# A change to a kernel

A Trainium2 kernel in Tile for eight cores. Each change is traced through the code before it is run; then its result is given, and at the end why.

## The inputs

From the reference program:

~~~python
D_MODEL = 1024
BATCH = 1
SEQ = 256
DEPTH = 2
HEAD_DIM = 64
D_MIX = D_MODEL
NSA_HEADS = (D_MIX // 2) // HEAD_DIM
NSA_KV_HEADS = 2
NSA_GROUP = NSA_HEADS // NSA_KV_HEADS
CMP_LEN = 32
CMP_STRIDE = 16
CMP_HIDDEN = 256
SLC_BLOCK = 64
SLC_TOPK = 16
WINDOW = 512
WIN_BLOCK = 128
SEL_QBLOCK = 64
N_BRANCH = 3
CONV_CH = D_MIX // 4
CONV_K = 31
RET_HEADS = (D_MIX // 4) // HEAD_DIM
RET_CHUNK = 128
ROPE_BASE = 10000.0
D_FF = ((8 * D_MODEL // 3 + 255) // 256) * 256
N_EXPERTS = 8
TOP_K = 2
MOE_BLOCK = 256
NSA_Q_W = NSA_HEADS * HEAD_DIM
NSA_KV_W = NSA_KV_HEADS * HEAD_DIM
NSA_GATE_W = NSA_HEADS * N_BRANCH
RET_W = RET_HEADS * HEAD_DIM
IN_SPLITS = (NSA_Q_W, NSA_KV_W, NSA_KV_W, NSA_KV_W, NSA_KV_W, NSA_KV_W, NSA_KV_W, NSA_GATE_W, 2 * CONV_CH, RET_W, RET_W, RET_W, RET_W)
D_IN = NSA_Q_W + 6 * NSA_KV_W + NSA_GATE_W + 2 * CONV_CH + 4 * RET_W
NEG_INF = -1e30
FORCE_SCORE = 1e9
EPS = 1e-6
kernel_name = 'hybrid_nsa_conformer_retention_moe'
def setup_float32(seed: int = 0) -> dict:
    key = jax.random.key(0)
    ks = jax.random.split(key, 20)
    L = DEPTH
    ND = (DEPTH + 1) // 2
    NM = DEPTH // 2
    nrm = lambda k, shape, s: jax.random.normal(k, shape, jnp.float32) * s
    return {
        'x': nrm(ks[0], (BATCH, SEQ, D_MODEL), 1.0),
        'ln_attn': 1.0 + nrm(ks[1], (L, D_MODEL), 0.1),
        'w_in': nrm(ks[2], (L, D_MODEL, D_IN), D_MODEL ** -0.5),
        'cmp_pe': nrm(ks[3], (L, 2, CMP_LEN, HEAD_DIM), 0.1),
        'cmp_w1': nrm(ks[4], (L, 2, CMP_LEN * HEAD_DIM, CMP_HIDDEN), (CMP_LEN * HEAD_DIM) ** -0.5),
        'cmp_w2': nrm(ks[5], (L, 2, CMP_HIDDEN, HEAD_DIM), CMP_HIDDEN ** -0.5),
        'conv_w': nrm(ks[6], (L, CONV_K, CONV_CH), CONV_K ** -0.5),
        'conv_b': nrm(ks[7], (L, CONV_CH), 0.02),
        'conv_ln_g': 1.0 + nrm(ks[8], (L, CONV_CH), 0.1),
        'conv_ln_b': nrm(ks[9], (L, CONV_CH), 0.02),
        'conv_pw': nrm(ks[10], (L, CONV_CH, CONV_CH), CONV_CH ** -0.5),
        'ret_gn': 1.0 + nrm(ks[11], (L, RET_W), 0.1),
        'w_out': nrm(ks[12], (L, D_MIX, D_MODEL), D_MIX ** -0.5),
        'ln_ffn': 1.0 + nrm(ks[13], (L, D_MODEL), 0.1),
        'ffn_w13': nrm(ks[14], (ND, D_MODEL, 2 * D_FF), D_MODEL ** -0.5),
        'ffn_w2': nrm(ks[15], (ND, D_FF, D_MODEL), D_FF ** -0.5),
        'router': nrm(ks[16], (NM, D_MODEL, N_EXPERTS), D_MODEL ** -0.5),
        'moe_w13': nrm(ks[17], (NM, N_EXPERTS, D_MODEL, 2 * D_FF), D_MODEL ** -0.5),
        'moe_w2': nrm(ks[18], (NM, N_EXPERTS, D_FF, D_MODEL), D_FF ** -0.5),
        'ln_final': 1.0 + nrm(ks[19], (D_MODEL,), 0.1),
    }
def setup_float32(seed=0):
    import zlib
    import numpy as np
    out = dict(_drawn_inputs(seed))
    spreads = {}
    factors = {'conv_ln_b': 3.084}
    for name, (base, spread) in spreads.items():
        noise = np.random.default_rng([zlib.crc32(name.encode()), seed]).standard_normal(out[name].shape)
        drawn = base * np.exp(spread * noise) if base else spread * noise
        out[name] = __import__('jax').numpy.asarray(drawn.astype(out[name].dtype))
    for name, factor in factors.items():
        out[name] = (out[name] * factor).astype(out[name].dtype)
    return out
def setup_inputs():
    return {k: jnp.asarray(v).astype(jnp.bfloat16) for k, v in setup_float32(0).items()}
~~~

## The kernel

This version passes the check below. Parts that the changes do not touch are left out, as marked.

~~~python
import numpy as np
import ml_dtypes
import concourse.bass as bass
from concourse import mybir
BF = mybir.dt.bfloat16
F32 = mybir.dt.float32
F16 = mybir.dt.float16
U32 = mybir.dt.uint32
I32 = mybir.dt.int32
A = mybir.AluOpType
AF = mybir.ActivationFunctionType
X = mybir.AxisListType.X
G8 = [list(range(8))]
ALL8 = ("core_a", "core_b", "hbm")
N1 = 96
N2 = 80
def input_shard_spec():
    return {
        "moe_w13": (None, ALL8, None, None),
        "moe_w2": (None, ALL8, None, None),
        "ffn_w2": (None, ALL8, None),
    }
def _tables():
# ... lines 24 to 41 left out
    rope = np.concatenate([np.tile(co, (4, 1)), np.concatenate([si, -si, si, -si], axis=0)], axis=1).astype(np.float16)
# ... lines 43 to 53 left out
def kernel(tc, ins, outs):
# ... lines 55 to 67 left out
    with tc.sbuf_pool(name="const", bufs=1) as cpool, \
# ... lines 69 to 73 left out
        def psum(shape, name):
            return pp.tile(shape, F32, name=name, tag="ps")
        dma = nc.sync.dma_start
        dma2 = nc.gpsimd.dma_start
        mm = nc.tensor.matmul
        V = nc.vector
        S = nc.scalar
        def act(out, in_, func, **kw):
            return nc.scalar.activation(out=out, in_=in_, func=func, **kw)
        nc.scalar.preload_act_table_set("natural_log_exp_and_others")
        ones_b = cpool.tile([128, 128], BF, name="ones_b")
        V.memset(ones_b[:], 1.0)
        ones_f = cpool.tile([128, 128], F32, name="ones_f")
        V.memset(ones_f[:], 1.0)
        ones_m = cpool.tile([128, 128], BF, name="ones_m")
        V.memset(ones_m[:], 1.0 / 256)
        epsn = cpool.tile([128, 2], F32, name="epsn")
        V.memset(epsn[:, 0:1], 1e-6)
        V.memset(epsn[:, 1:2], 1e-5)
        wz = cpool.tile([128, 512], F16, name="wz")
        V.memset(wz[:], 0.0)
        xf = opool.tile([128, 2, 1024], BF, name="xf", offset=33344)
        for a in range(2):
            dma(out=xf[:, a, :], in_=ins["x"][0, 128 * a:128 * a + 128, :])
        cb = cpool.tile([128, 833], BF, name="cb")
        dma(out=cb[:], in_=cb_d[:, :])
        xs = cpool.tile([32, 1024], BF, name="xs")
        dma(out=xs[:], in_=ins["x"][0, bass.ds(pid * 32, 32), :])
        rows = cpool.tile([104, 128], BF, name="rows")
        dma(out=rows[0:16, :], in_=ins["ln_attn"].rearrange("l (k p) -> (l k) p", p=128))
        dma(out=rows[40:104, :], in_=ins["cmp_pe"].rearrange("l v (j r) d -> (l v j) (r d)", r=2))
        dma2(out=rows[16:32, :], in_=ins["ln_ffn"].rearrange("l (k p) -> (l k) p", p=128))
        dma2(out=rows[32:40, :], in_=ins["ln_final"].rearrange("(k p) -> k p", p=128))
        crows = cpool.tile([8, 128], BF, name="crows")
# ... lines 108 to 113 left out
        ident_b = cb[:, 0:128]
        causal_b = cb[:, 128:256]
# ... lines 116 to 120 left out
        valid = cb[:, 832:833]
        gates = []
        cws = {}
        def after(inst):
            gates.append(inst)
        def bulk(out, in_):
            i = dma(out=out, in_=in_)
            if gates:
                tc.add_manual_dep(i.ins, gates[-1].ins.name,
                                  mybir.DependencyInfo(mybir.DependencyClass.Sync, mybir.DependencyReason.DATA),
                                  reason="keep bulk loads out of the exchanges' way")
            return i
        def load_win(l):
            w = opool.tile([128, 8, 739], BF, name=f"win{l}", offset=(17408, 61440)[l])
# ... lines 135 to 141 left out
            def more(n):
                for c0, m, d0 in todo[:n]:
                    bulk(out=w[:, :, d0:d0 + m], in_=s[:, :, bass.ds(c0, m)])
                del todo[:n]
                return w
            return more
        def load_cmp(l, part=(0, 1)):
            if l not in cws:
                cws[l] = (opool.tile([128, 2, 16, 64], BF, name=f"cw1_{l}", offset=(29248, 73280)[l]),
                          wpool.tile([64, 2, 64], BF, name=f"cw2_{l}"))
            w, w2 = cws[l]
            for v in part:
                bulk(out=w[:, v], in_=ins["cmp_w1"][l, v].rearrange("(j p) h -> p j h", p=128)[:, :, bass.ds(sub * 64, 64)])
                bulk(out=w2[:, v], in_=ins["cmp_w2"][l, v, bass.ds(sub * 64, 64), :])
            return w, w2
        def load_post(l):
            wo = opool.tile([96, 8, 1024], BF, name=f"wo{l}", offset=(45056, 17408)[l])
            wob = opool.tile([128, 2, 1024], BF, name=f"wob{l}", offset=(38016, 33792)[l])
            bulk(out=wob[:], in_=ins["w_out"][l, 512:768, :].rearrange("(m p) n -> p m n", p=128))
            bulk(out=wo[0:64], in_=ins["w_out"][l, 0:512, :].rearrange("(r p) n -> p r n", p=64))
            bulk(out=wo[64:96], in_=ins["w_out"][l, 768:1024, :].rearrange("(r p) n -> p r n", p=32))
            return wo, wob
# ... lines 164 to 167 left out
        rope = cpool.tile([128, 2, 256], F16, name="rope")
        dma(out=rope[:].rearrange("p a t -> p (a t)"), in_=rp_d[:, :])
        pc = cpool.tile([128, 392], F16, name="pc")
        dma(out=pc[:], in_=pc_d[bass.ds(pid, 1), :, :].rearrange("a p n -> (a p) n"))
        onehot = pc[:, 384:392]
        cwr = cpool.tile([64, 32], BF, name="cwr")
        gnb = cpool.tile([128, 2, 32], BF, name="gnb")
# ... lines 175 to 178 left out
        pwn = cpool.tile([128, 2, 2, 256], BF, name="pwn")
        dma2(out=pwn[:], in_=ins["conv_pw"].rearrange("l (j p) n -> p l j n", p=128))
        rt = cpool.tile([128, 8, 8], BF, name="rt")
        dma2(out=rt[:], in_=ins["router"][0].rearrange("(k p) e -> p k e", p=128))
        def load_ffn():
            fw = opool.tile([128, 8 * 704 + 3 * 1024], BF, name="fw", offset=0)
            fw13 = fw[:, 0:5632].rearrange("p (k n) -> p k n", k=8)
            fw2 = fw[:, 5632:8704].rearrange("p (m n) -> p m n", m=3)
            s13 = ins["ffn_w13"][0].rearrange("(k p) n -> p k n", p=128)
            for b in range(2):
                bulk(out=fw13[:, :, 352 * b:352 * b + 352], in_=s13[:, :, bass.ds(2816 * b + pid * 352, 352)])
            return fw13, fw2
        def load_ffn2(fw2):
            bulk(out=fw2[:, 0:2, :], in_=ins["ffn_w2"][0, 0:256, :].rearrange("(m p) n -> p m n", p=128))
            bulk(out=fw2[0:96, 2, :], in_=ins["ffn_w2"][0, 256:352, :])
# ... lines 194 to 196 left out
        def load_ew13(n):
            for h in range(half[0], half[0] + n):
                j, b = h // 2, h % 2
                if b == 1:
                    bulk(out=ew13[j][:, 1], in_=e13[:, :, 2816 + 256 * j:2816 + 256 * j + 256])
                    continue
                if j < 7:
                    t = wpool.tile([128, 2, 8, 256], BF, name=f"ew13_{j}")
                else:
                    t = opool.tile([128, 2, 8, 256], BF, name=f"ew13_{j}", offset=45056 + 8192 * (j - 7))
                bulk(out=t[:, 0], in_=e13[:, :, 256 * j:256 * j + 256])
                ew13.append(t)
            half[0] += n
        e2 = ins["moe_w2"][0, 0].rearrange("(m p) n -> p m n", p=128)
        ew2 = []
        def load_ew2():
            for u in range(2):
                t = opool.tile([128, 22, 512], BF, name=f"ew2_{u}", offset=22528 * u)
                for m in range(0, 22, 4):
                    n = min(4, 22 - m)
                    bulk(out=t[:, m:m + n, :], in_=e2[:, m:m + n, 512 * u:512 * u + 512])
                ew2.append(t)
        ident = cpool.tile([128, 128], F16, name="ident")
        V.tensor_copy(ident[:], ident_b)
        xT = apool.tile([128, 8, 32], F32, name="xT0", tag="xA")
# ... lines 222 to 226 left out
        colT = cpool.tile([128, 104], F32, name="colT")
# ... lines 228 to 230 left out
        peT = cpool.tile([128, 64], BF, name="peT")
        V.tensor_copy(peT[:], colT[:, 40:104])
        pwr = cpool.tile([128, 2, 2, 256], BF, name="pwr")
        lt = {}
        def conv_consts():
            rt32 = cpool.tile([128, 8, 8], F32, name="rt32")
            nc.gpsimd.tensor_copy(rt32[:], rt[:])
            cwT = cpool.tile([128, 18], F32, name="cwT")
# ... lines 239 to 246 left out
            ccol = cpool.tile([128, 2, 8], F32, name="ccol")
# ... lines 248 to 252 left out
            for l in range(2):
                t = cpool.tile([128, 8, 32], BF, name=f"wd{l}")
# ... lines 255 to 258 left out
        def pw_consts():
            selm = cpool.tile([128, 2, 64], BF, name="selm")
            V.tensor_copy(selm[:].rearrange("p m (r q) -> p m r q", r=4), ident_b.rearrange("p (r m q) -> p m r q", m=2, q=16))
            for l in range(2):
                p = psum([128, 2, 256], "p_pwr")
                for m in range(2):
                    for j in range(2):
                        mm(p[64 * j:64 * j + 64, m, :], lhsT=selm[:, m, :], rhs=pwn[:, l, j, :], start=True, stop=True)
                S.copy(out=pwr[:, l], in_=p[:])
        def rstd_of(out, in_, scale, eps_col, tmp):
            act(tmp, in_, AF.Ln, scale=scale, bias=eps_col)
            act(out, tmp, AF.Exp, scale=-0.5)
        def sync_dep(later, earlier):
            tc.add_manual_dep(later.ins, earlier.ins.name,
                              mybir.DependencyInfo(mybir.DependencyClass.Sync, mybir.DependencyReason.DATA),
                              reason="placed behind it")
        def behind(later, earlier):
            tc.add_manual_dep(later.ins, earlier.ins.name,
                              mybir.DependencyInfo(mybir.DependencyClass.NoSync, mybir.DependencyReason.DATA),
                              reason="order on one engine")
        def warm(after_i, n):
            p = psum([128, 512], "p_warm")
            for _ in range(n):
                sync_dep(mm(p[:], lhsT=ident[:], rhs=wz[:], start=True, stop=True), after_i)
        def tables(name, after_i):
            sync_dep(nc.scalar.preload_act_table_set(name), after_i)
        hl = []
        def norm(xT, gcol, name, want32=False):
            sq = tpool.tile([128, 8, 32], BF, name="sq")
            act(sq[:], xT[:], AF.Square)
            xg = tpool.tile([128, 8, 32], F32, name="xg")
# ... lines 290 to 294 left out
            r = tpool.tile([128, 2, 32], F32, name="rstd")
            rstd_of(r[:, 1, :], p[:], 1.0 / 1024, epsn[:, 0:1], r[:, 0, :])
            rb = r[:, 1, :].unsqueeze(1).to_broadcast([128, 8, 32])
            h = apool.tile([128, 8, 32], F16, name=f"h_{name}", tag="h")
            if want32:
                h32 = apool.tile([128, 8, 32], F32, name=f"h32_{name}")
# ... lines 301 to 304 left out
            return h
        def gather(src, dst, pattern):
            with tc.collective(replica_groups=G8, shared_outs=[dst], sems=1) as cc:
                inc = cc.remote_dma_broadcast_einops(dst, src, remote_sem=cc.sems[0], repeat=pattern)
                cc.wait_inc(cc.sems[0], inc, acquire=[dst])
        def exchange(src, dst, pattern):
            with tc.collective(replica_groups=G8, shared_outs=[dst], sems=1) as cc:
                inc = cc.remote_dma_broadcast_einops(dst, src, remote_sem=cc.sems[0], rearrange=pattern)
                cc.wait_inc(cc.sems[0], inc, acquire=[dst])
        def alltoall(src, dst):
            with tc.collective(replica_groups=G8, shared_outs=[dst], sems=1) as cc:
                inc = cc.remote_dma_broadcast_einops(dst, src, remote_sem=cc.sems[0], rearrange="R p S f -> S p R f")
                cc.wait_inc(cc.sems[0], inc, acquire=[dst])
        def all_tokens(h, name):
            ha = apool.tile([128, 8, 256], F16, name="ha_" + name, tag="ha")
            gather(h[:].rearrange("p k t -> p (k t)"), ha[:], "R p f -> S p R f")
            return ha
        def kview(ha, k):
            return ha[:, :, 32 * k:32 * k + 32]
        def v3(ap):
            return ap.rearrange("p (r t) -> p r t", r=8)
        def cmp_bias(l, cw1):
            p = psum([64, 2], "p_pe")
            for v in range(2):
                for j in range(16):
                    mm(p[:, v:v + 1], lhsT=cw1[:, v, j, :],
                       rhs=peT[:, 32 * l + 16 * v + j:32 * l + 16 * v + j + 1], start=(j == 0), stop=(j == 15))
            b = cpool.tile([64, 2], F32, name=f"peb{l}")
            V.tensor_copy(b[:], p[:])
            return b
        def mixer(l, xT, hv, hk, win, cmpw, post, peb, w_cks, w_csr, w_of):
            cw1, cw2 = cmpw
            def proj(c0, out, m):
                for k in range(8):
                    o, h = hv(out, k)
                    i = mm(o, lhsT=win[:, k, c0:c0 + m], rhs=h, start=(k == 0), stop=(k == 7))
                return i
# ... lines 342 to 346 left out
            c2 = apool.tile([128, 2, 256], F16, name=f"c2{l}", tag="c2")
# ... lines 348 to 357 left out
            qT = apool.tile([64, 256], F16, name=f"qT{l}", tag="qT")
            ksT = apool.tile([64, 256], F16, name=f"ksT{l}", tag="ksT")
            kwT = apool.tile([64, 256], F16, name=f"kwT{l}", tag="kwT")
# ... lines 361 to 371 left out
            ch = tpool.tile([64, 2, 15], F32, name="ch")
            V.tensor_tensor(out=ch[:], in0=pch[:, :, 0:15], in1=peb[:].unsqueeze(2).to_broadcast([64, 2, 15]), op=A.add)
            ce = tpool.tile([64, 2, 15], F32, name="ce")
# ... lines 375 to 377 left out
            ch16 = tpool.tile([64, 2, 15], F16, name="ch16")
            V.tensor_tensor(out=ch16[:], in0=ch[:], in1=ce[:], op=A.mult)
            pck = psum([64, 80], "p_ck")
            mm(pck[:, 0:15], lhsT=cw2[:, 0, :], rhs=ch16[:, 0, :], start=True, stop=True)
            mm(pck[0:15, 16:80], lhsT=ch16[:, 1, :], rhs=cw2[:, 1, :], start=True, stop=True)
            cks = apool.tile([64, 80], F32, name=f"cks{l}", tag="cks")
            nc.gpsimd.memset(cks[:], 0.0)
            V.tensor_copy(cks[:, 0:15], pck[:, 0:15])
            cks_i = V.tensor_copy(cks[0:15, 16:80], pck[0:15, 16:80])
            ckr = apool.tile([64, 8, 80], F32, name=f"ckr{l}", tag="ckr")
            gather(cks[:], ckr[:], "R p f -> S p R f")
            w_cks(cks_i)
            pA = psum([128, 256], "p_A")
            pB = psum([128, 512], "p_B")
            for b, kT in ((0, ksT), (1, kwT)):
                mm(pA[:, 128 * b:128 * b + 128], lhsT=ident_b, rhs=causal_b, start=True, stop=False)
                mm(pA[:, 128 * b:128 * b + 128], lhsT=qT[:, 0:128], rhs=kT[:, 0:128], start=False, stop=True)
            for b, kT in ((0, ksT), (1, kwT)):
                mm(pB[:, 256 * b:256 * b + 256], lhsT=qT[:, 128:256], rhs=kT[:], start=True, stop=False)
                mm(pB[:, 256 * b + 128:256 * b + 256], lhsT=ident_b, rhs=causal_b, start=False, stop=True)
            mx = tpool.tile([128, 2, 3], F32, name="mx")
            nmx = tpool.tile([128, 2, 3], F32, name="nmx")
            pr = tpool.tile([128, 800], F16, name="pr")
            sm = tpool.tile([128, 2, 3], F32, name="sm")
            def exps(segs):
                for src, c0, n, a, b in segs:
                    act(pr[:, c0:c0 + n], src, AF.Exp, scale=0.125, bias=nmx[:, a, b:b + 1], accum_out=sm[:, a, b:b + 1])
# ... lines 405 to 413 left out
            eg3 = tpool.tile([128, 2, 3], F32, name="eg3")
# ... lines 415 to 417 left out
            ec = tpool.tile([32, 256], F32, name="ec")
# ... lines 419 to 421 left out
            hc = apool.tile([128, 288], F16, name=f"hc{l}", tag="hc")
            nc.gpsimd.memset(hc[:], 0.0)
            hg = tpool.tile([32, 256], F16, name="hg")
            V.tensor_tensor(out=hg[:], in0=p2[64:96, :], in1=ec[:], op=A.mult)
            for q in range(4):
                nc.gpsimd.tensor_copy(hc[32 * q:32 * q + 32, 30 - q:286 - q], hg[:])
            p3 = psum([128, 256], "p_3")
            proj(384, p3[:], 128)
            rr = tpool.tile([128, 2, 256], F16, name="rr")
# ... lines 431 to 435 left out
            rqk = apool.tile([64, 2, 256], F16, name=f"rqk{l}", tag="rqk")
            S.copy(out=rqk[:], in_=prr[:])
            wt = tpool.tile([128, 2, 3], F32, name="wt")
            V.reciprocal(out=wt[:, :, 1:3], in_=sm[:, :, 1:3])
            V.tensor_tensor(out=wt[:, :, 1:3], in0=wt[:, :, 1:3], in1=eg3[:, :, 1:3], op=A.mult)
            dg = tpool.tile([128, 2, 3, 128], F16, name="dg")
            def diag(a, b):
                V.tensor_scalar(out=dg[:, a, b, :], in0=ident[:], scalar1=wt[:, a, b:b + 1], scalar2=None, op0=A.mult)
# ... lines 444 to 447 left out
            for i in range(8):
                mm(pcv[:], lhsT=lt["wd"][l][:, i, :], rhs=hc[:, 4 * i:4 * i + 256], start=(i == 0), stop=(i == 7))
            cx = tpool.tile([32, 256], F16, name="cx")
            act(cx[:], pcv[:], AF.Identity, bias=lt["cwT"][0:32, 16 + l:17 + l])
            pc2 = psum([16, 2, 256], "p_c2")
            for m in range(2):
                mm(pc2[:, m, :], lhsT=ident[0:32, 16 * m:16 * m + 16], rhs=cx[:], start=True, stop=True)
            csr = apool.tile([16, 8, 2, 32], F16, name=f"csr{l}", tag="csr")
            csr_i = S.copy(out=csr[:].rearrange("q s m t -> q m s t"), in_=pc2[:].rearrange("q m (s t) -> q m s t", s=8))
            cvr = apool.tile([128, 64], F16, name=f"cvr{l}", tag="cvr")
            exchange(csr[:].rearrange("q s m t -> q s (m t)"), cvr[:], "R q S f -> S (R q) f")
            mine = ckr[:, bass.ds(grp_v * 4, 4), :]
            cka = tpool.tile([64, 2, 80], F32, name="cka")
            V.tensor_tensor(out=cka[:], in0=mine[:, 0:2, :], in1=mine[:, 2:4, :], op=A.add)
            kcT = tpool.tile([64, 15], F16, name="kcT")
            vc = tpool.tile([15, 64], F16, name="vc")
# ... lines 464 to 469 left out
            V.reduce_max(out=mx[:, :, 0], in_=pC[:, :, 0:15], axis=X)
            V.tensor_scalar(out=nmx[:, :, 0], in0=mx[:, :, 0], scalar1=-0.125, scalar2=None, op0=A.mult)
            exps([(pC[:, 0, 0:15], 768, 15, 0, 0), (pC[:, 1, 0:15], 784, 15, 1, 0)])
            p4 = psum([128, 2, 224], "p_4")
            for a in range(2):
                for k in range(8):
                    behind(mm(p4[:, a, :], lhsT=hk[:, k, 128 * a:128 * a + 128], rhs=win[:, k, 512:736], start=(k == 0), stop=(k == 7)), pc_i)
# ... lines 477 to 479 left out
            rpt = tpool.tile([128, 384], F16, name="rpt")
            V.tensor_tensor(out=rpt[:], in0=prs[:], in1=pc[:, 0:384], op=A.mult)
            vv = apool.tile([128, 2, 192], F16, name=f"vv{l}", tag="vv")
            S.copy(out=vv[:], in_=p4[:, :, 0:192])
            eg = tpool.tile([128, 2, 32], F32, name="eg")
# ... lines 485 to 487 left out
            sg = tpool.tile([128, 2, 32], F32, name="sg")
# ... lines 489 to 494 left out
            pt = apool.tile([128, 2, 384], F16, name=f"pt{l}", tag="pt")
# ... lines 496 to 513 left out
            cd = tpool.tile([128, 2, 32], F32, name="cd")
            V.tensor_tensor(out=cd[:], in0=cvr[:].rearrange("p (m t) -> p m t", m=2),
                            in1=pmu[:].unsqueeze(1).to_broadcast([128, 2, 32]), op=A.subtract)
            cq = tpool.tile([128, 2, 32], BF, name="cq")
# ... lines 518 to 526 left out
            ptc = tpool.tile([15, 256], F16, name="ptc")
            S.copy(out=ptc[:], in_=pTc[:])
            st = tpool.tile([128, 2, 6], F32, name="st")
            mv = tpool.tile([128, 2, 2], F32, name="mv")
# ... lines 531 to 533 left out
            rs = tpool.tile([128, 2, 2], F32, name="rs")
            rstd_of(rs[:, 1, :], mv[:, :, 1], 1.0, epsn[:, 1:2], rs[:, 0, :])
            ro = tpool.tile([128, 2, 32], F32, name="ro")
            ro16 = tpool.tile([128, 2, 32], F16, name="ro16")
# ... lines 538 to 541 left out
            of = apool.tile([96, 256], F16, name=f"of{l}", tag="of")
# ... lines 543 to 545 left out
            for a in range(2):
                mm(prt[:, 128 * a:128 * a + 128], lhsT=ro16[:, a, :], rhs=ident[:], start=True, stop=True)
            of2_i = V.tensor_copy(of[64:96, :], prt[:])
            fr = apool.tile([96, 8, 32], F16, name=f"fr{l}", tag="fr")
            exchange(of[:].rearrange("p (s t) -> p s t", s=8), fr[:], "R p S f -> S p R f")
            w_of(of2_i)
            if l == 0:
                pw_consts()
            warm(of_i, 8)
            ls = tpool.tile([128, 2, 32], F32, name="lns")
            rstd_of(ls[:, 1, :], pva[:], 1.0, epsn[:, 1:2], ls[:, 0, :])
            z = tpool.tile([128, 3, 2, 32], F32, name="z")
# ... lines 558 to 566 left out
            u16 = tpool.tile([128, 2, 32], F16, name="u16")
# ... lines 568 to 572 left out
            t16 = tpool.tile([128, 2, 32], F16, name="t16")
# ... lines 574 to 579 left out
            xc = apool.tile([128, 8, 32], F32, name=f"xc{l}", tag="xc")
# ... lines 581 to 585 left out
            xn = apool.tile([128, 8, 32], F32, name=f"xm{l}", tag="xB")
            V.tensor_tensor(out=xn[:], in0=xc[:], in1=py[:], op=A.add)
            return xn
        def reduce_back(xT, ysrc, name, tag="xA", last=None):
            yr = apool.tile([128, 8, 256], F16, name="yr_" + name, tag="hk")
            if last is not None:
                warm(last, 7)
            alltoall(ysrc[:], yr[:])
            p = psum([128, 256], "p_yr")
            for r in range(8):
                i = mm(p[:], lhsT=ident[:], rhs=yr[:, r, :], start=(r == 0), stop=(r == 7))
            xn = apool.tile([128, 8, 32], F32, name="xr_" + name, tag=tag)
            V.tensor_tensor(out=xn[:].rearrange("p k t -> p (k t)"), in0=xT[:].rearrange("p k t -> p (k t)"), in1=p[:], op=A.add)
            return xn
        def swiglu(pab, out, n):
            s = tpool.tile([128, 256], F32, name="sil", bufs=2)
            act(s[0:n, 0:pab.shape[2]], pab[:, 0, :], AF.Silu)
            return V.tensor_tensor(out=out, in0=s[0:n, 0:pab.shape[2]], in1=pab[:, 1, :], op=A.mult)
        warm(first, 3)
        ss = cpool.tile([128, 4], F32, name="ss")
        jk = apool.tile([128, 2, 1024], BF, name="jk", tag="ysrc")
        act(jk[:, 0, :], xf[:, 0, :], AF.Square, accum_out=ss[:, 0:1])
        V.scalar_tensor_tensor(out=jk[:, 1, :], in0=xf[:, 1, :], scalar=1.0, in1=xf[:, 1, :], op0=A.mult, op1=A.mult,
                               accum_out=ss[:, 1:2])
        rstd_of(ss[:, 2:4], ss[:, 0:2], 1.0 / 1024, epsn[:, 0:1], ss[:, 0:2])
        xr = apool.tile([128, 2, 1024], F16, name="xr", tag="ha")
        V.tensor_scalar(out=xr[:, 0, :], in0=xf[:, 0, :], scalar1=ss[:, 2:3], scalar2=None, op0=A.mult)
        act(xr[:, 1, :], xf[:, 1, :], AF.Copy, scale=ss[:, 3:4])
        hk = apool.tile([128, 8, 256], F16, name="hk_0", tag="hk")
# ... lines 615 to 626 left out
        ld = {}
        def hv1(out, k, a=None):
            if a is None:
                return v3(out), kview(ha, k)
            return out.rearrange("p (r t) -> p r t", r=4), ha[:, 4 * a:4 * a + 4, 32 * k:32 * k + 32]
        def load_some(n):
            def go(i):
                after(i)
                load_ew13(n)
            return go
        def cks0(i):
            after(i)
            ld["post"] = load_post(0)
            ld["win1"] = load_win(1)
            ld["win1"](2)
        def csr0(i):
            after(i)
            ld["fw"] = load_ffn()
            load_ffn2(ld["fw"][1])
        def of0(i):
            after(i)
            ld["cmp1"] = load_cmp(1)
            load_ew13(2)
        def hv0(out, k, a=None):
            return (out, hk[:, k, :]) if a is None else (out, hk[:, k, 128 * a:128 * a + 128])
        xT = mixer(0, xT, hv0, hk, win0, cmp0, lambda: ld["post"], None, cks0, csr0, of0)
# ... lines 653 to 658 left out
        fa = apool.tile([128, 3, 256], F16, name="fa")
        for i, n in ((0, 128), (1, 128), (2, 96)):
            p = psum([128, 2, 256], "p_f")
            for b in range(2):
                for k in range(8):
                    m_ = mm(v3(p[0:n, b, :]), lhsT=fw13[:, k, 352 * b + 128 * i:352 * b + 128 * i + n], rhs=kview(ha, k),
                            start=(k == 0), stop=(k == 7))
            m_ = swiglu(p[0:n], fa[0:n, i, :], n)
        tables("natural_log_exp_and_others", m_)
        ysrc = apool.tile([128, 8, 8, 32], F16, name="ysrc0", tag="ysrc")
        for n2 in range(4):
            p = psum([128, 2, 256], "p_y")
            for u in range(2):
                n = 2 * n2 + u
                for i, kk in ((0, 128), (1, 128), (2, 96)):
                    last = mm(p[:, u, :], lhsT=fw2[0:kk, i, 128 * n:128 * n + 128], rhs=fa[0:kk, i, :], start=(i == 0), stop=(i == 2))
            eng = S.copy if n2 % 2 == 0 else V.tensor_copy
            y_i = eng(out=ysrc[:, :, 2 * n2:2 * n2 + 2, :].rearrange("p s u t -> p u s t"), in_=p[:].rearrange("p u (s t) -> p u s t", s=8))
        after(y_i)
        load_ew13(2)
# ... lines 679 to 682 left out
        hk1 = apool.tile([128, 8, 256], F16, name="hk_1", tag="hk")
# ... lines 684 to 691 left out
        hs = apool.tile([16, 2, 1024], F16, name="hs", tag="ha")
# ... lines 693 to 696 left out
        lg = tpool.tile([48, 8], F32, name="lg")
        m1 = tpool.tile([48, 8], F32, name="m1")
        i1 = tpool.tile([48, 8], U32, name="i1")
        f1 = tpool.tile([48, 2], F32, name="f1")
        oh = tpool.tile([48, 2, 8], F32, name="oh")
        gt = tpool.tile([48, 4], F32, name="gt")
        gs = apool.tile([16, 2, 8], F16, name="gs")
        V.tensor_copy(lg[:], plg[:])
        V.max(out=m1[:], in_=lg[:])
        V.tensor_tensor(out=gt[:, 0:1], in0=m1[:, 1:2], in1=m1[:, 0:1], op=A.subtract)
        tables("silu_and_others", act(gt[:, 1:2], gt[:, 0:1], AF.Exp))
        V.max_index(out=i1[:], in_max=m1[:], in_values=lg[:])
        V.tensor_scalar(out=gt[:, 2:3], in0=gt[:, 1:2], scalar1=1.0, scalar2=None, op0=A.add)
        V.tensor_copy(f1[:], i1[:, 0:2])
        V.reciprocal(out=gt[:, 2:3], in_=gt[:, 2:3])
        V.tensor_tensor(out=gt[:, 3:4], in0=gt[:, 1:2], in1=gt[:, 2:3], op=A.mult)
# ... lines 713 to 717 left out
        for u in range(2):
            for a in range(2):
                p = psum([16, 512], "p_tr")
                for k in range(4):
                    i = mm(p[:, 128 * k:128 * k + 128], lhsT=h[:, 4 * u + k, 16 * a:16 * a + 16], rhs=ident[:], start=True, stop=True)
                eng = V.tensor_copy if (u, a) == (1, 0) else S.copy
                eng(out=hs[:, a, 512 * u:512 * u + 512], in_=p[:])
        warm(i, 9)
        hx = apool.tile([128, 2, 1024], F16, name="hx", tag="hk")
        gx = apool.tile([128, 2, 8], F16, name="gx")
        with tc.collective(replica_groups=G8, shared_outs=[hx[:], gx[:]], sems=2) as cc:
            inc0 = cc.remote_dma_broadcast_einops(hx[:].rearrange("q a d -> q (a d)"), hs[:].rearrange("q a d -> q (a d)"),
                                                  remote_sem=cc.sems[0], repeat="R q f -> S (R q) f")
            inc1 = cc.remote_dma_broadcast_einops(gx[:].rearrange("q a d -> q (a d)"), gs[:].rearrange("q a d -> q (a d)"),
                                                  remote_sem=cc.sems[1], repeat="R q f -> S (R q) f")
            cc.wait_inc(cc.sems[0], inc0, acquire=[hx[:]])
            cc.wait_inc(cc.sems[1], inc1, acquire=[gx[:]])
        ms = apool.tile([128, 2], BF, name="ms")
        ge = apool.tile([128, 2], F32, name="ge")
        mine = gx[:, :, bass.ds(pid_v, 1)].rearrange("p a o -> p (a o)")
        after(V.tensor_scalar(out=ms[:], in0=mine, scalar1=0.0, scalar2=None, op0=A.is_gt))
# ... lines 739 to 746 left out
        pos = apool.tile([128, 2], F32, name="pos")
        V.tensor_copy(pos[:], pp_[:, 0:2])
        cnt = apool.tile([128, 1], I32, name="cnt")
        V.tensor_copy(cnt[:], pp_[:, 2:3])
        def pick(base, n, tag):
            sel = apool.tile([128, 2, n], F16, name=f"sel{tag}", tag="sel")
            selg = apool.tile([128, 2, n], F16, name=f"selg{tag}", tag="selg")
            selT = apool.tile([n, 256], F16, name=f"selT{tag}", tag="selT" + tag[0])
            xe = tpool.tile([128, 8, n], F16, name=f"xe{tag}", tag="z")
            for a in range(2):
                V.tensor_scalar(out=sel[:, a, :], in0=iota[:, base:base + n], scalar1=pos[:, a:a + 1], scalar2=ms32[:, a:a + 1],
                                op0=A.is_equal, op1=A.mult)
            for a in range(2):
                V.tensor_scalar(out=selg[:, a, :], in0=iota[:, base:base + n], scalar1=pos[:, a:a + 1], scalar2=ge[:, a:a + 1],
                                op0=A.is_equal, op1=A.mult)
            for u in range(2):
                p = psum([128, 4, n], "p_g")
                for k in range(4):
                    for a in range(2):
                        mm(p[:, k, :], lhsT=hx[:, a, 512 * u + 128 * k:512 * u + 128 * k + 128], rhs=sel[:, a, :],
                           start=(a == 0), stop=(a == 1))
                eng = S.copy if u == 0 else V.tensor_copy
                eng(out=xe[:, 4 * u:4 * u + 4, :], in_=p[:])
            p = psum([n, 2, 128], "p_sT")
            for a in range(2):
                mm(p[:, a, :], lhsT=selg[:, a, :], rhs=ident[:], start=True, stop=True)
            V.tensor_copy(selT[:], p[:].rearrange("p a t -> p (a t)"))
            return xe, selT
        def hidden(xe, n, tag):
            ea = tpool.tile([128, 22, n], F16, name=f"ea{tag}", tag="ls" if tag == "a" else "eab")
            for i in range(22):
                p = psum([128, 2, n], "p_e")
                for b in range(2):
                    for k in range(8):
                        mm(p[:, b, :], lhsT=ew13[i // 2][:, b, k, 128 * (i % 2):128 * (i % 2) + 128], rhs=xe[:, k, :],
                           start=(k == 0), stop=(k == 7))
                m_ = swiglu(p[:], ea[:, i, :], 128)
            return ea, m_
        def project(ea, n, u, tag):
            py = psum([n, 512], "p_ye")
            for i in range(22):
                mm(py[:], lhsT=ea[:, i, :], rhs=ew2[u][:, i, :], start=(i == 0), stop=(i == 21))
            ye = tpool.tile([n, 512], F16, name=f"ye{u}{tag}", tag=("pr", "prw")[u])
            S.copy(out=ye[:, 0:256], in_=py[:, 0:256])
            V.tensor_copy(ye[:, 256:512], py[:, 256:512])
            return ye
        def tokens(ap):
            return ap.rearrange("p (a s q) -> p s a q", a=2, s=8)
        ms32 = apool.tile([128, 2], F32, name="ms32")
        V.tensor_copy(ms32[:], ms[:])
        ysx = apool.tile([128, 8, 256], F16, name="ysx", tag="ha")
        nc.gpsimd.memset(ysx[:], 0.0)
        xe, selT = pick(0, N1, "a")
        ea, m_ = hidden(xe, N1, "a")
        many = nc.values_load(cnt[0:1, 0:1], engines=[mybir.EngineType.PE, mybir.EngineType.Activation, mybir.EngineType.DVE],
                              min_val=0, max_val=256)
        with tc.If(many > N1):
            for r in range(2):
                xe2, selT2 = pick(N1 + N2 * r, N2, f"b{r}")
# ... lines 806 to 813 left out
        tables("natural_log_exp_and_others", m_)
        xn = apool.tile([128, 8, 32], F32, name="xr_1", tag="xA")
        yrs = []
        ysrc2 = apool.tile([128, 2, 8, 4, 32], F16, name="ysrc1", tag="ysrc")
        for u in range(2):
            ysrc = ysrc2[:, u]
            ye = project(ea, N1, u, "a")
            for n in range(4):
                p = psum([128, 256], "p_sc")
                mm(p[:], lhsT=ident[:], rhs=ysx[:, 4 * u + n, :], start=True, stop=False)
                last = mm(p[:], lhsT=ye[:, 128 * n:128 * n + 128], rhs=selT[:], start=False, stop=True)
                o = ysrc[:, :, n, :].rearrange("p s (a q) -> p s a q", a=2)
                if n % 2 == 0:
                    S.copy(out=o, in_=tokens(p[:]))
                else:
                    V.tensor_copy(o, tokens(p[:]))
            yr = apool.tile([128, 8, 128], F16, name=f"yr_1{u}", tag=("hk", "ckr")[u])
# ... lines 831 to 839 left out
        sq = tpool.tile([128, 8, 32], BF, name="sq")
        xg = tpool.tile([128, 8, 32], BF, name="xgf")
# ... lines 842 to 848 left out
        rf = tpool.tile([32, 2], F32, name="rf")
        rstd_of(rf[:, 1:2], pss[:], 1.0 / 1024, epsn[0:32, 0:1], rf[:, 0:1])
        for u in range(2):
            os_ = apool.tile([32, 512], BF, name=f"os{u}")
            for v in range(2):
                p = psum([32, 256], "p_tr")
                for k in range(2):
                    mm(p[:, 128 * k:128 * k + 128], lhsT=xg[:, 4 * u + 2 * v + k, :], rhs=ident_b, start=True, stop=True)
                if v == 0:
                    act(os_[:, 0:256], p[:], AF.Copy, scale=rf[:, 1:2])
                else:
                    V.tensor_scalar(out=os_[:, 256:512], in0=p[:], scalar1=rf[:, 1:2], scalar2=None, op0=A.mult)
            oa = opool.tile([32, 8, 512], BF, name=f"oa{u}", offset=45056 + 8192 * u)
            gather(os_[:], oa[:], "R p f -> S p R f")
            dma(out=outs[0][0][:, 512 * u:512 * u + 512].rearrange("(r p) d -> p r d", p=32), in_=oa[:])
~~~

## The check

Each version is built for the chip and then run in the instruction-level simulator with its race detector on. The run must end, and the outputs must be finite and agree with the reference within bounds. A version can fail by a data race, a semaphore race, a deadlock, NaN or inf, wrong values, a read of memory that it has not written, or a refusal by the build. The simulator fills memory that was never written with NaN and refuses most reads of bytes that still belong to an earlier tile. Tile gives a tile its slot at its first write; tiles of one tag take their slots in the order in which the code first writes them, while other ready work may be reordered; a deadlock over slots is found when the kernel is built.

## Change 1, to the kernel above

~~~diff
--- before.py
+++ after.py
@@ -121,12 +121,12 @@
         valid = cb[:, 832:833]
         gates = []
         cws = {}
-        def after(inst):
-            gates.append(inst)
+        def after(*inst):
+            gates[:] = inst
         def bulk(out, in_):
             i = dma(out=out, in_=in_)
-            if gates:
-                tc.add_manual_dep(i.ins, gates[-1].ins.name,
+            for g in gates:
+                tc.add_manual_dep(i.ins, g.ins.name,
                                   mybir.DependencyInfo(mybir.DependencyClass.Sync, mybir.DependencyReason.DATA),
                                   reason="keep bulk loads out of the exchanges' way")
             return i
@@ -377,8 +377,17 @@
             V.reciprocal(out=ce[:], in_=ce[:])
             ch16 = tpool.tile([64, 2, 15], F16, name="ch16")
             V.tensor_tensor(out=ch16[:], in0=ch[:], in1=ce[:], op=A.mult)
+            pA = psum([128, 256], "p_A")
+            pB = psum([128, 512], "p_B")
+            for b, kT in ((0, ksT), (1, kwT)):
+                mm(pA[:, 128 * b:128 * b + 128], lhsT=ident_b, rhs=causal_b, start=True, stop=False)
+                mm(pA[:, 128 * b:128 * b + 128], lhsT=qT[:, 0:128], rhs=kT[:, 0:128], start=False, stop=True)
+            for b, kT in ((0, ksT), (1, kwT)):
+                mm(pB[:, 256 * b:256 * b + 256], lhsT=qT[:, 128:256], rhs=kT[:], start=True, stop=False)
+                sc_i = mm(pB[:, 256 * b + 128:256 * b + 256], lhsT=ident_b, rhs=causal_b, start=False, stop=True)
             pck = psum([64, 80], "p_ck")
-            mm(pck[:, 0:15], lhsT=cw2[:, 0, :], rhs=ch16[:, 0, :], start=True, stop=True)
+            ck_i = mm(pck[:, 0:15], lhsT=cw2[:, 0, :], rhs=ch16[:, 0, :], start=True, stop=True)
+            behind(ck_i, sc_i)
             mm(pck[0:15, 16:80], lhsT=ch16[:, 1, :], rhs=cw2[:, 1, :], start=True, stop=True)
             cks = apool.tile([64, 80], F32, name=f"cks{l}", tag="cks")
             nc.gpsimd.memset(cks[:], 0.0)
@@ -387,14 +396,6 @@
             ckr = apool.tile([64, 8, 80], F32, name=f"ckr{l}", tag="ckr")
             gather(cks[:], ckr[:], "R p f -> S p R f")
             w_cks(cks_i)
-            pA = psum([128, 256], "p_A")
-            pB = psum([128, 512], "p_B")
-            for b, kT in ((0, ksT), (1, kwT)):
-                mm(pA[:, 128 * b:128 * b + 128], lhsT=ident_b, rhs=causal_b, start=True, stop=False)
-                mm(pA[:, 128 * b:128 * b + 128], lhsT=qT[:, 0:128], rhs=kT[:, 0:128], start=False, stop=True)
-            for b, kT in ((0, ksT), (1, kwT)):
-                mm(pB[:, 256 * b:256 * b + 256], lhsT=qT[:, 128:256], rhs=kT[:], start=True, stop=False)
-                mm(pB[:, 256 * b + 128:256 * b + 256], lhsT=ident_b, rhs=causal_b, start=False, stop=True)
             mx = tpool.tile([128, 2, 3], F32, name="mx")
             nmx = tpool.tile([128, 2, 3], F32, name="nmx")
             pr = tpool.tile([128, 800], F16, name="pr")
@@ -424,7 +425,7 @@
             hg = tpool.tile([32, 256], F16, name="hg")
             V.tensor_tensor(out=hg[:], in0=p2[64:96, :], in1=ec[:], op=A.mult)
             for q in range(4):
-                nc.gpsimd.tensor_copy(hc[32 * q:32 * q + 32, 30 - q:286 - q], hg[:])
+                V.tensor_copy(hc[32 * q:32 * q + 32, 30 - q:286 - q], hg[:])
             p3 = psum([128, 256], "p_3")
             proj(384, p3[:], 128)
             rr = tpool.tile([128, 2, 256], F16, name="rr")
@@ -449,6 +450,11 @@
                 mm(pcv[:], lhsT=lt["wd"][l][:, i, :], rhs=hc[:, 4 * i:4 * i + 256], start=(i == 0), stop=(i == 7))
             cx = tpool.tile([32, 256], F16, name="cx")
             act(cx[:], pcv[:], AF.Identity, bias=lt["cwT"][0:32, 16 + l:17 + l])
+            p4 = psum([128, 2, 224], "p_4")
+            def proj4(a):
+                return [mm(p4[:, a, :], lhsT=hk[:, k, 128 * a:128 * a + 128], rhs=win[:, k, 512:736], start=(k == 0), stop=(k == 7))
+                        for k in range(8)]
+            p40 = proj4(0)
             pc2 = psum([16, 2, 256], "p_c2")
             for m in range(2):
                 mm(pc2[:, m, :], lhsT=ident[0:32, 16 * m:16 * m + 16], rhs=cx[:], start=True, stop=True)
@@ -470,10 +476,8 @@
             V.reduce_max(out=mx[:, :, 0], in_=pC[:, :, 0:15], axis=X)
             V.tensor_scalar(out=nmx[:, :, 0], in0=mx[:, :, 0], scalar1=-0.125, scalar2=None, op0=A.mult)
             exps([(pC[:, 0, 0:15], 768, 15, 0, 0), (pC[:, 1, 0:15], 784, 15, 1, 0)])
-            p4 = psum([128, 2, 224], "p_4")
-            for a in range(2):
-                for k in range(8):
-                    behind(mm(p4[:, a, :], lhsT=hk[:, k, 128 * a:128 * a + 128], rhs=win[:, k, 512:736], start=(k == 0), stop=(k == 7)), pc_i)
+            for i in proj4(1):
+                behind(i, pc_i)
             prs = psum([128, 384], "p_rs")
             mm(prs[:, 0:256], lhsT=rqk[:, 1, 0:128], rhs=rqk[:, 0, :], start=True, stop=True)
             mm(prs[:, 256:384], lhsT=rqk[:, 1, 128:256], rhs=rqk[:, 0, 128:256], start=True, stop=True)
@@ -548,10 +552,10 @@
             of2_i = V.tensor_copy(of[64:96, :], prt[:])
             fr = apool.tile([96, 8, 32], F16, name=f"fr{l}", tag="fr")
             exchange(of[:].rearrange("p (s t) -> p s t", s=8), fr[:], "R p S f -> S p R f")
-            w_of(of2_i)
+            w_of(of_i, of2_i)
             if l == 0:
                 pw_consts()
-            warm(of_i, 8)
+            warm(of_i, 3)
             ls = tpool.tile([128, 2, 32], F32, name="lns")
             rstd_of(ls[:, 1, :], pva[:], 1.0, epsn[:, 1:2], ls[:, 0, :])
             z = tpool.tile([128, 3, 2, 32], F32, name="z")
@@ -630,8 +634,8 @@
                 return v3(out), kview(ha, k)
             return out.rearrange("p (r t) -> p r t", r=4), ha[:, 4 * a:4 * a + 4, 32 * k:32 * k + 32]
         def load_some(n):
-            def go(i):
-                after(i)
+            def go(*i):
+                after(*i)
                 load_ew13(n)
             return go
         def cks0(i):
@@ -643,8 +647,8 @@
             after(i)
             ld["fw"] = load_ffn()
             load_ffn2(ld["fw"][1])
-        def of0(i):
-            after(i)
+        def of0(*i):
+            after(*i)
             ld["cmp1"] = load_cmp(1)
             load_ew13(2)
         def hv0(out, k, a=None):
@@ -664,7 +668,6 @@
                     m_ = mm(v3(p[0:n, b, :]), lhsT=fw13[:, k, 352 * b + 128 * i:352 * b + 128 * i + n], rhs=kview(ha, k),
                             start=(k == 0), stop=(k == 7))
             m_ = swiglu(p[0:n], fa[0:n, i, :], n)
-        tables("natural_log_exp_and_others", m_)
         ysrc = apool.tile([128, 8, 8, 32], F16, name="ysrc0", tag="ysrc")
         for n2 in range(4):
             p = psum([128, 2, 256], "p_y")
@@ -674,6 +677,8 @@
                     last = mm(p[:, u, :], lhsT=fw2[0:kk, i, 128 * n:128 * n + 128], rhs=fa[0:kk, i, :], start=(i == 0), stop=(i == 2))
             eng = S.copy if n2 % 2 == 0 else V.tensor_copy
             y_i = eng(out=ysrc[:, :, 2 * n2:2 * n2 + 2, :].rearrange("p s u t -> p u s t"), in_=p[:].rearrange("p u (s t) -> p u s t", s=8))
+            if n2 == 2:
+                tables("natural_log_exp_and_others", y_i)
         after(y_i)
         load_ew13(2)
         ld["peb"] = cmp_bias(1, ld["cmp1"][0])
@@ -704,7 +709,7 @@
         V.tensor_copy(lg[:], plg[:])
         V.max(out=m1[:], in_=lg[:])
         V.tensor_tensor(out=gt[:, 0:1], in0=m1[:, 1:2], in1=m1[:, 0:1], op=A.subtract)
-        tables("silu_and_others", act(gt[:, 1:2], gt[:, 0:1], AF.Exp))
+        act(gt[:, 1:2], gt[:, 0:1], AF.Exp)
         V.max_index(out=i1[:], in_max=m1[:], in_values=lg[:])
         V.tensor_scalar(out=gt[:, 2:3], in0=gt[:, 1:2], scalar1=1.0, scalar2=None, op0=A.add)
         V.tensor_copy(f1[:], i1[:, 0:2])
@@ -721,7 +726,8 @@
                 for k in range(4):
                     i = mm(p[:, 128 * k:128 * k + 128], lhsT=h[:, 4 * u + k, 16 * a:16 * a + 16], rhs=ident[:], start=True, stop=True)
                 eng = V.tensor_copy if (u, a) == (1, 0) else S.copy
-                eng(out=hs[:, a, 512 * u:512 * u + 512], in_=p[:])
+                h_i = eng(out=hs[:, a, 512 * u:512 * u + 512], in_=p[:])
+        tables("silu_and_others", h_i)
         warm(i, 9)
         hx = apool.tile([128, 2, 1024], F16, name="hx", tag="hk")
         gx = apool.tile([128, 2, 8], F16, name="gx")
@@ -787,8 +793,7 @@
             for i in range(22):
                 mm(py[:], lhsT=ea[:, i, :], rhs=ew2[u][:, i, :], start=(i == 0), stop=(i == 21))
             ye = tpool.tile([n, 512], F16, name=f"ye{u}{tag}", tag=("pr", "prw")[u])
-            S.copy(out=ye[:, 0:256], in_=py[:, 0:256])
-            V.tensor_copy(ye[:, 256:512], py[:, 256:512])
+            S.copy(out=ye[:], in_=py[:])
             return ye
         def tokens(ap):
             return ap.rearrange("p (a s q) -> p s a q", a=2, s=8)
@@ -798,6 +803,7 @@
         nc.gpsimd.memset(ysx[:], 0.0)
         xe, selT = pick(0, N1, "a")
         ea, m_ = hidden(xe, N1, "a")
+        ye = project(ea, N1, 0, "a")
         many = nc.values_load(cnt[0:1, 0:1], engines=[mybir.EngineType.PE, mybir.EngineType.Activation, mybir.EngineType.DVE],
                               min_val=0, max_val=256)
         with tc.If(many > N1):
@@ -811,22 +817,24 @@
                         mm(p[:], lhsT=ye2[:, 128 * n:128 * n + 128], rhs=selT2[:], start=True, stop=True)
                         o = ysx[:, 4 * u + n, :]
                         V.tensor_tensor(out=o, in0=p[:], in1=o, op=A.add)
-        tables("natural_log_exp_and_others", m_)
         xn = apool.tile([128, 8, 32], F32, name="xr_1", tag="xA")
         yrs = []
         ysrc2 = apool.tile([128, 2, 8, 4, 32], F16, name="ysrc1", tag="ysrc")
         for u in range(2):
             ysrc = ysrc2[:, u]
-            ye = project(ea, N1, u, "a")
+            if u == 1:
+                ye = project(ea, N1, 1, "a")
             for n in range(4):
                 p = psum([128, 256], "p_sc")
                 mm(p[:], lhsT=ident[:], rhs=ysx[:, 4 * u + n, :], start=True, stop=False)
                 last = mm(p[:], lhsT=ye[:, 128 * n:128 * n + 128], rhs=selT[:], start=False, stop=True)
                 o = ysrc[:, :, n, :].rearrange("p s (a q) -> p s a q", a=2)
-                if n % 2 == 0:
+                if u == 1 and n % 2 == 0:
                     S.copy(out=o, in_=tokens(p[:]))
                 else:
-                    V.tensor_copy(o, tokens(p[:]))
+                    c_i = V.tensor_copy(o, tokens(p[:]))
+                if u + n == 0:
+                    tables("natural_log_exp_and_others", c_i)
             yr = apool.tile([128, 8, 128], F16, name=f"yr_1{u}", tag=("hk", "ckr")[u])
             alltoall(ysrc[:].rearrange("p s n t -> p s (n t)"), yr[:])
             yrs.append(yr)
@@ -848,16 +856,21 @@
                 mm(pss[:], lhsT=sq[:, k, :], rhs=ones_b[:, 0:1], start=(k == 0), stop=(k == 7))
         rf = tpool.tile([32, 2], F32, name="rf")
         rstd_of(rf[:, 1:2], pss[:], 1.0 / 1024, epsn[0:32, 0:1], rf[:, 0:1])
+        oss = [apool.tile([32, 512], BF, name=f"os{u}") for u in range(2)]
+        oas = [opool.tile([32, 8, 512], BF, name=f"oa{u}", offset=45056 + 8192 * u) for u in range(2)]
         for u in range(2):
-            os_ = apool.tile([32, 512], BF, name=f"os{u}")
             for v in range(2):
                 p = psum([32, 256], "p_tr")
                 for k in range(2):
                     mm(p[:, 128 * k:128 * k + 128], lhsT=xg[:, 4 * u + 2 * v + k, :], rhs=ident_b, start=True, stop=True)
                 if v == 0:
-                    act(os_[:, 0:256], p[:], AF.Copy, scale=rf[:, 1:2])
+                    act(oss[u][:, 0:256], p[:], AF.Copy, scale=rf[:, 1:2])
                 else:
-                    V.tensor_scalar(out=os_[:, 256:512], in0=p[:], scalar1=rf[:, 1:2], scalar2=None, op0=A.mult)
-            oa = opool.tile([32, 8, 512], BF, name=f"oa{u}", offset=45056 + 8192 * u)
-            gather(os_[:], oa[:], "R p f -> S p R f")
-            dma(out=outs[0][0][:, 512 * u:512 * u + 512].rearrange("(r p) d -> p r d", p=32), in_=oa[:])
+                    V.tensor_scalar(out=oss[u][:, 256:512], in0=p[:], scalar1=rf[:, 1:2], scalar2=None, op0=A.mult)
+        with tc.collective(replica_groups=G8, shared_outs=[oas[0][:], oas[1][:]], sems=2) as cc:
+            inc = [cc.remote_dma_broadcast_einops(oas[u][:], oss[u][:], remote_sem=cc.sems[u], repeat="R p f -> S p R f")
+                   for u in range(2)]
+            for u in range(2):
+                cc.wait_inc(cc.sems[u], inc[u], acquire=[oas[u][:]])
+        for u in range(2):
+            dma(out=outs[0][0][:, 512 * u:512 * u + 512].rearrange("(r p) d -> p r d", p=32), in_=oas[u][:])
~~~

### Trace

1. The hunks, in order.
   - `after(*inst)` replaces the gate list; `bulk` adds one Sync edge per gate.
   - pA, pB (PSUM tag "ps") move ahead of pck; `behind(ck_i, sc_i)` is added.
   - Four copies hg -> hc move from GpSimd to VectorE.
   - p4 is first written before pc2: `proj4(0)` early, `proj4(1)` behind `pc_i`.
   - `w_of(of_i, of2_i)`; `warm(of_i, 3)`; `go` and `of0` take `*i`.
   - `tables(...)` calls move in the FFN, router and expert parts.
   - `project` evacuates py with one `S.copy`.
   - `ye = project(ea, N1, 0, "a")` moves in front of `tc.If(many > N1)`; only u = 1 is projected after it.
   - The scatter copies for u = 0 all go to VectorE.
   - The two final gathers become one collective with two semaphores, on os0/os1 and oa0/oa1.

2. Gates. Do the callers match the new signatures? `w_cks(cks_i)` reaches `cks0(i)` with one argument and the csr callback takes one; `w_of(of_i, of2_i)` reaches `of0(*i)` or `go(*i)`. `gates[:] = inst` takes a tuple. Before, only `gates[-1]` mattered, so a single-instruction call leaves the same edge. Could the extra gate `of_i` wait on a load issued behind it? `of_i` is an earlier producer of the mixer, whose result feeds the same exchange as `of2_i`, and the loads gated by it (cmp1, ew13) feed later work. No cycle is visible in the printed lines.

3. pA and pB. The operands qT, ksT, kwT and the constants exist before ch16. Bytes: pA is 256 x 4 = 1024, pB is 512 x 4 = 2048, one bank each. Trip b = 0 of pB starts columns 0:256, then adds the causal mask on 128:256 with start=False, where the bits are set; trip b = 1 starts at 256, clearing the bits of the whole bank, after group 0 is finished. The Trainium skill's PSUM page says matmuls complete in program order and that only bits are cleared, so the data of group 0 survives. `behind(ck_i, sc_i)` points from a later instruction to an earlier one; ck_i feeds none of the score matmuls. That is sound.

4. hc. `V.tensor_copy(hc[32 * q:32 * q + 32, 30 - q:286 - q], hg[:])`: q = 0 writes partitions 0-31, columns 30:286; q = 3 writes partitions 96-127, columns 27:283, all within 288. One input in SBUF, output in SBUF, legal for VectorE. The GpSimd memset of hc precedes them on another engine, and the tracked write-after-write on one tile orders it. This closes.

5. p4. The shape is 2 x 224 x 4 = 1792 bytes, one bank. Can `proj4(1)` open while group 0 is unfinished? Its matmuls write the same bank of the same tile p4 and come later in the code, so they follow group 0's in queue order; they are also behind `pc_i`, while group 0 reads only hk and win. Once group 0 has ended, the clearing by group 1's start touches bits only. hk stays allocated for the mixer, as `proj4(1)` reads it later still. Does the longer life of p4 starve tag "ps"? Between the two halves come pc2 and the pC and kc work; pA and pB have been read by the exps of lines 405-413 (partly left out). The slot count lies in lines 69-73, left out, so this is a modest open risk.

6. Tables. In the FFN the preload now follows y_i at n2 = 2, an `S.copy`; the Silu uses are all earlier and the copy at n2 = 2 needs no special set. In the router part h_i at (1,1) is an `S.copy`, bound before use, and Exp of gt is earlier in code. In the last part c_i is bound at u = 0, n = 0, since `u == 1 and n % 2 == 0` is false there. All names exist.

7. Moved projection. `project` allocates `ye = tpool.tile([n, 512], F16, ..., tag=("pr", "prw")[u])`. For u = 0 the tag is "pr". Its write, `S.copy(out=ye[:], in_=py[:])`, now comes before the If. Its readers are `mm(p[:], lhsT=ye[:, 128 * n:128 * n + 128], rhs=selT[:], ...)` for n = 0..3 at u = 0, after the If. So ye0a holds a "pr" slot across the whole If.

8. What does the If allocate in that tag? Its body runs r = 0, 1, with ye2 as lhsT for `ysx[:, 4 * u + n, :]`, so it covers u = 0 and u = 1. The call making ye2 is in lines 806-813, left out, but `project` with its `n, u, tag` signature is the only printed source of such a tile, and it gives "pr" at u = 0 whatever `tag` says. The first-write order of "pr" is now ye0a, ye0b0, ye0b1; before it was ye0b0, ye0b1, ye0a.

9. How many slots has "pr"? The tpool line is left out. `swiglu` asks for `bufs=2` explicitly on a tpool tile, which would be idle if the pool gave two. The expert code also separates tiles that must coexist: ea takes "ls" or "eab", selT takes "selT" + tag[0]. ye has no such split, which fitted the old order, where no "a" ye lived across the If. One slot is thus the strong reading.

10. With one slot: ye0b0 at r = 0, u = 0 needs the slot of ye0a. That is released only after the four scatter matmuls at u = 0. Those come after the If in code, and each group's first matmul reads ysx, which the If body updates through `V.tensor_tensor(out=o, in0=p[:], in1=o, op=A.add)`. The If is scheduled as one unit, so nothing after it can slip inside. ye0b0 waits for the release, the release waits for the If, and the If contains ye0b0. Whether `many > N1` holds at run time is irrelevant, as slots are assigned at build.

11. Evacuation and tail. `S.copy(out=ye[:], in_=py[:])` reads 512 fp32, one bank, into fp16 SBUF: legal. The final collective has one semaphore per destination and waits on both with acquire before the output DMAs. oa0 at 45056 and oa1 at 53248 do not overlap if the offsets are in elements of 2 bytes or in bytes, since 8 x 512 x 2 = 8192. All four os writes precede the sends as tracked producers.

12. Weighing: the pA/pB move, p4, hc, the gates and the tail close on the printed lines, p4's slot pressure being the smaller doubt. The leading fault is ye0a in tag "pr" held across an If whose body needs the same slot, a cycle met when the kernel is built, on every input. The forecast is a slot deadlock, resting on a single-buffered tpool.

Verdict before the run: it deadlocks (chance of passing: 13 in 100).

### Result

The version deadlocked.

~~~text
concourse.bass_interp.DeadlockException: Deadlock detected!
Tile yr_10_3234 (needed by I-3235, InstRemoteDMABroadcastHostgenTriggerAnt from kernel.py::315) is waiting for a slot of tag 'hk' of pool 'act' (bufs=1); all of that tag's slots are held by hx_1568.
Tile ye0b0_2617 (needed by I-2120, BassTileConditionalBlock from kernel.py::809) is waiting for a slot of tag 'pr' of pool 'tmp' (bufs=1); all of that tag's slots are held by ye0a_2106.
If the tiles on a line above must be live at the same time, raise bufs= for their tag or give some of them another tag.
Core 0, ins I-3218, InstMatmult from kernel.py::829 deadlocked waiting for instruction I-3168, InstTensorTensor from kernel.py::819 to complete in instruction I-3218
Core 0, ins I-3218, InstMatmult from kernel.py::829 deadlocked waiting for instruction I-3213, InstMatmult from kernel.py::817 to start in instruction I-3218
Core 0, ins I-3219, InstMatmult from kernel.py::830 deadlocked waiting for instruction I-3218, InstMatmult from kernel.py::829 to start in instruction I-3219
Core 0, ins I-3219, InstMatmult from kernel.py::830 deadlocked waiting for instruction I-3213, InstMatmult from kernel.py::817 to start in instruction I-3219
Core 0, ins I-3220, InstTensorCopy from kernel.py::835 deadlocked waiting for instruction I-3219, InstMatmult from kernel.py::830 to complete in instruction I-3220
Core 0, ins I-3220, InstTensorCopy from kernel.py::835 deadlocked waiting for instruction I-3213, InstMatmult from kernel.py::817 to start in instruction I-3220
Core 0, ins I-3221, InstLoadActFuncSet from kernel.py::284 deadlocked waiting for instruction I-3220, InstTensorCopy from kernel.py::835 to complete in instruction I-3221
Core 0, ins I-3223, InstMatmult from kernel.py::829 deadlocked waiting for instruction I-3171, InstTensorTensor from kernel.py::819 to complete in instruction I-3223
[cut]
~~~

## Trying a fix

Step 10 holds: ye0a_2106 keeps the only 'pr' slot of pool 'tmp', while ye0b0_2617 needs it inside conditional block I-2120. The hx_1568 line follows, since the block's pick still reads hx. Only ye0a needs another tag; printed dg is dead and large enough. The message is cut.

~~~diff
--- before.py
+++ after.py
@@ -793,5 +793,5 @@
             for i in range(22):
                 mm(py[:], lhsT=ea[:, i, :], rhs=ew2[u][:, i, :], start=(i == 0), stop=(i == 21))
-            ye = tpool.tile([n, 512], F16, name=f"ye{u}{tag}", tag=("pr", "prw")[u])
+            ye = tpool.tile([n, 512], F16, name=f"ye{u}{tag}", tag=("dg" if tag == "a" else "pr", "prw")[u])
             S.copy(out=ye[:], in_=py[:])
             return ye
~~~

Only ye0a moves to dg, so ye0b0 and ye0b1 find pr free, and ye1a still follows the block in prw. The dg slot holds 2 x 3 x 128 x 2 = 1536 bytes against ye0a's 1024, so no space is added. The last printed use of dg is in the mixer. Left-out users of dg are an unlikely risk; a race or wrong value hidden by the deadlock, in the final two-semaphore collective for instance, weighs more. Chance of passing: 86 in 100.

The patched version passed the check.

The run confirms that the deadlock is gone and that the other moves pass with it; no hunk was tested alone, and the patched version was not run on a chip. The patch cures the fault and keeps the early projection; ye0a now waits only for the last use of the mixer's `dg` tile, which comes earlier in the code. That `dg` is dead by then was likely rather than shown: its readers are in left-out lines. The u = 1 projection stays behind the If, so `"prw"` needs no change.

## Why change 1 failed

A slot is free only after the last reader of its tile, and a Tile `If` is scheduled as one unit. A tile that is written before the If, and whose last reader must wait for the If, must therefore not hold the only slot of a tag from which the body takes a tile. Here the reader must wait because each scatter group's first matmul reads `ysx`, which the body updates. The rule comes from Tile's slot rule and its scheduling of an If. Before the change both `project(ea, N1, u, "a")` calls came after the If, which protected these lines.

On a chip. The build stops while the instructions are being ordered, so no program exists and nothing reaches a chip.

The trace in hindsight. The forecast was right, and by the true cause. Steps 7, 8 and 10 decided it: the longer life of ye0a, the tag that ignores `tag`, and the release behind the If.

Step 6 holds on the printed lines, and the patched version passed with the same moved preloads. Step 8's first-write order of `"pr"` is incomplete: the mixer's `pr = tpool.tile([128, 800], F16, name="pr")` takes that tag by default and comes first in each layer. This does not touch the cycle.

Step 9 inferred one slot from `bufs=2` in `swiglu`, and the message confirms it. Step 8 rested on left-out lines for the call, and the tile's name in the message confirms that. Step 5's doubt about tag "ps" is settled: the patched version passed with p4 moved. The trace did not foresee the 'hk' line.

To carry over. When a tile's first write is moved in front of a Tile `If` while its readers stay behind it and depend on what the If does, check whether the If's body takes a tile of the same tag, and how many slots that tag has.
